# A change to a kernel

A Trainium2 kernel in raw Bass. Each change is traced through the code before it is run; then its result is given, and at the end why.

## The inputs

From the reference program:

~~~python
D_MODEL = 1024
BATCH = 1
SEQ = 256
DEPTH = 2
N_MIXERS = 2
N_Q_HEADS = 8
N_KV_HEADS = 2
HEAD_DIM = D_MODEL // N_Q_HEADS
Q_PER_KV = N_Q_HEADS // N_KV_HEADS
ROT_DIM = HEAD_DIM // 4
ROPE_THETA = 500000.0
WINDOW = 128
BLOCK = 128
D_RNN = 3 * D_MODEL // 2
N_RNN_BLOCKS = 16
RNN_BLOCK_W = D_RNN // N_RNN_BLOCKS
CONV_W = 4
CONV_LEFT = 2
LRU_C = 8.0
D_FF = 4 * D_MODEL
DN_ALPHA = (2.0 * DEPTH) ** 0.25
DN_BETA = (8.0 * DEPTH) ** -0.25
LN_EPS = 1e-5
ADA_INIT = 0.5
N_ATTN_LAYERS = (DEPTH + N_MIXERS - 1) // N_MIXERS
N_RNN_LAYERS = DEPTH // N_MIXERS
DEPTH_2 = 1
GRID_W = 64
CTX_LEN = 256
D_HY = D_MODEL // 4
D_HG = D_MODEL // 2
D_FN = D_MODEL // 4
D_MIX = D_HY + D_HG + D_FN
HY_ORDER = 2
HY_SHORT_CONV = 3
HY_BANDS = 16
HY_EMB_DIM = 1 + 2 * HY_BANDS
HY_FILTER_HIDDEN = 64
HY_DECAY_TARGET = 1e-2
HY_FAST_DECAY_PCT = 0.3
HY_SLOW_DECAY_PCT = 1.5
D_HY_PROJ = (HY_ORDER + 1) * D_HY
HG_HEAD_DIM = 128
HG_HEADS = D_HG // HG_HEAD_DIM
HG_CHUNK = 64
FN_GROUPS = 4
def setup_inputs(seed=0):
    out = dict(first_inputs(seed))
    for name, value in second_inputs(seed + 1).items():
        if name != "x":
            out[name + "_2"] = value
    return out
def setup_inputs(seed=0):
    import zlib
    import numpy as np
    out = dict(_drawn_inputs(seed))
    spreads = {}
    factors = {'attn_sinks': 8.0,
     'rnn_conv_b': 3.234,
     'rnn_b_a': 31.35,
     'rnn_b_x': 27.615,
     'ctx_2': 25.58,
     'c_ctx_2': 8.0,
     'hy_conv_b_2': 4.297,
     'hy_filt_b1_2': 2.976,
     'hy_filt_b2_2': 2.761,
     'hy_bias_2': 2.977,
     'hg_norm_g_2': 2.816,
     'fn_b_2': 8.0,
     'fn_norm_g_2': 2.697,
     'hy_filt_freq_2': 2.799,
     'hy_norm_g_2': 4.267}
    for name, (base, spread) in spreads.items():
        noise = np.random.default_rng([zlib.crc32(name.encode()), seed]).standard_normal(out[name].shape)
        drawn = base * np.exp(spread * noise) if base else spread * noise
        out[name] = __import__('jax').numpy.asarray(drawn.astype(out[name].dtype))
    for name, factor in factors.items():
        out[name] = (out[name] * factor).astype(out[name].dtype)
    return out
~~~

## The kernel

This version passes the check below. Parts that the changes do not touch are left out, as marked.

~~~python
import collections
import math
import numpy as np
import concourse.bass as bass
from concourse import mybir
F32 = mybir.dt.float32
F32R = mybir.dt.float32r
U32 = mybir.dt.uint32
I32 = mybir.dt.int32
ALU = mybir.AluOpType
ACT = mybir.ActivationFunctionType
AX = mybir.AxisListType.X
D, S, P = 1024, 256, 128
# ... lines 14 to 16 left out
NE = 16
# ... lines 18 to 22 left out
RING = 6
# ... lines 24 to 28 left out
def _cols(spec):
    at, out = 0, {}
    for name, n in spec:
        out[name] = (at, at + n)
        at += n
    return out, at
# ... lines 35 to 41 left out
T2COL, T2N = _cols([("dc", 512), ("ds", 512), ("ic", 512), ("is", 512), ("flc", 512), ("fls", 512),
                    ("fcc", 128), ("fcs", 128), ("lmask", 1024), ("iota", 16), ("zf", 256), ("decf", 512), ("decb", 512)])
W_QKV, W_ATT, W_MLP0, W_RNN, W_MLP1, W_IN2, W_OUT2, W_MOE, W_END = 0, 12, 20, 84, 132, 196, 224, 232, 424
# ... lines 45 to 48 left out
RNN_AT = {key: W_RNN + n for n, key in enumerate(RNN_SEQ)}
A2_TURNS = ((0,), (1, 12), (2,), (3, 13), (4, 14), (5, 15), (6, 7), ())
A2_ORDER = [8, 9, 10, 11] + [c for turn in A2_TURNS for c in turn] + list(range(16, 24))
ADA_COL = [2 * j for j in range(48)] + [96 + 2 * j for j in A2_ORDER]
POOL_PIECES = (1, 6, 11)
MOD_FIRST, MOD_LN0, MOD_LN1, MOD_LN2, MOD_CTX, MOD_POS, MOD_MOE = range(7)
MOE_SEQ = [(0, "g", n) for n in range(4)] + [(0, "u", n) for n in range(4)]
# ... lines 56 to 61 stand in the diff
    mlp = "ww" + "wawaww" * 8
    pieces = lambda chunks: "".join(2 * c for c in chunks)
    order = pieces("a" * 8 + "w" * 6 + "a" * 8 + "wa" * 4 + mlp)
    for b in range(NB):
        order += "aa" + "ww" * (b < 14) + "w" * (b >= 3)
    mlp = "ww" + "".join("w" + "a" * (len(turn) > 0) + "w" + "a" * (len(turn) > 1) + "ww" for turn in A2_TURNS)
# ... lines 68 to 70 left out
    for piece in range(2 * N_CHUNKS):
        kind = "p" if piece in POOL_PIECES else order[piece]
        out.append((kind, n[kind]))
        n[kind] += 1
    assert n["w"] == W_END
    return out
STREAM = stream_order()
# ... lines 78 to 96 stand in the diff
    act dve pool
    lam_abs lam_exp silu_c silu_c2 silu_cc ones
    t2 x_high x_low x_add x_next
    qk_out rope_mm rope_ps qk v_out score_mm sc smax exp prob pt_mm pt pv_mm ot
    mean_mm xc sq var_mm root
    relu relu2 h_high h_low
    xp gt xcv gate_mm gate_ps gates ti_read tl scan gelu y_gated
    f_sig sin_mm sin_arg sin filt_mm hs kf_mm kf v_val kc kct_mm kct st_mm st
    q_sig q_out zp g_sig g_out fz conv_done
# ... lines 106 to 112 stand in the diff
        self.nc = nc
        self.total = 53208
        self.base = (nc.sbuf_base + 31) // 32 * 32
        self.at = 0
        view, rounded, place = self.view, self.rounded, self.place
        PS = self.PS = nc.alloc_psum_tensor("ps", [P, 8, 512], F32)
        kt = lambda ap, n=KT: ap.rearrange("p (k t) -> p k t", k=n)
        self.kt = kt
        self.ring = view("ring", place(RING * HALF), RING * HALF)
        self.WH = rounded("w_high", place(SLOTS * HALF), SLOTS * HALF)
        self.WL = rounded("w_low", place(SLOTS * HALF), SLOTS * HALF)
        self.X = kt(view("x", place(2048), 2048))
        aT1, aT2, aC = place(2048), place(2048), place(2048)
        self.T1, self.T2 = kt(view("t_one", aT1, 2048)), kt(view("t_two", aT2, 2048))
        self.CB = view("cond", aC, 2048).rearrange("p (a n) -> p a n", a=2)
        self.MOD = view("mod", place(160), 160)
        self.PAR = view("par", place(PN), PN)
        self.RPAR = view("rpar", place(RN), RN, BW)
        self.ident = view("ident", place(P), P)
        self.ONES = view("ones", place(P), P)
        aM = place(384)
        self.MISC = view("misc", aM, 384)
        self.RS = view("rs", place(512), 512)
        aKF = place(2048)
        self.KF = view("kf", aKF, 2048)
        place(P)
        aX, aXL = place(4096), place(4096)
        self.XH = rounded("x_high", aX, 4096).rearrange("p (s k t) -> p s k t", s=2, k=KT)
        self.XL = rounded("x_low", aXL, 4096).rearrange("p (s k t) -> p s k t", s=2, k=KT)
        aB = self.at
# ... lines 143 to 151 left out
        self.ada_halves = [view("ada_half", aT1 + 1024 * j, 1024) for j in range(2)]
# ... lines 153 to 160 left out
        self.H1 = tuple(rounded("h1_" + n, aB + m * 1024, 1024).rearrange("p (a n) -> p a n", a=2) for m, n in enumerate(("high", "low")))
# ... lines 162 to 171 left out
        self.GT, self.Y = pbt("gt", aB, 4096, NB), pbt("y", aT1, 4096, NB)
# ... lines 173 to 188 left out
        self.HS = view("hs", aT1, 1024).rearrange("p (o b c) -> p o b c", o=2, b=2)
        self.HD = view("hd", aT1 + 1024, 1024).rearrange("p (o b c) -> p o b c", o=2, b=2)
# ... lines 191 to 208 left out
        self.QKP = ((self.QP, self.KP), (view("qp", aT1 + 512, 1024), view("kp", aTab2 + T2COL["decf"][0], 1024)))
# ... lines 210 to 214 left out
        self.ONEHOT = view("onehot", aB + 7168, 2 * CAP).rearrange("p (b s) -> p b s", b=2)
        self.SCAT = view("scat", aB + 8448, 1280).rearrange("p (i t) -> p i t", i=5)
        self.ROUT = view("rout", aB + 9728, 1024)
        self.MTAB = view("moe_tab", aB + 10752, MN)
        self.SGe, self.HE = (view(n, aX + 5120 + m * 1024, 1024).rearrange("p (a n) -> p a n", a=2) for m, n in enumerate(("sge", "he")))
# ... lines 220 to 225 stand in the diff
        return a
    def view(self, name, a, n, p=P):
        assert a + n <= self.total
        lo = a // 8 * 8
        return self.nc.alloc_sbuf_tensor_at(f"{name}_{lo}_{n}", [p, a + n - lo], F32, offset=self.base + 4 * lo)[:, a - lo:]
# ... lines 231 to 244 left out
    def piece(self, c):
# ... lines 246 to 252 left out
class Order:
    def __init__(self, engine, own):
        self.engine, self.own, self.sem, self.counts = engine, own, None, {}
    def __call__(self, op, *a, inc=None, **k):
        if self.sem is not None:
            self.engine.wait_ge(self.sem, self.counts[self.sem])
        self.sem = inc or self.own
        self.counts[self.sem] = self.counts.get(self.sem, 0) + 1
        return op(*a, **k).then_inc(self.sem, 1)
def load_program(nc, m, s, arrived, stream, moe, outT):
    sp = nc.sync
    groups = {}
    for c in range(2 * N_CHUNKS):
        if c >= RING:
            kind, n = STREAM[c - RING]
            if kind == "w" and WHOLE[n]:
                sp.wait_ge(s.used, n + 1)
            elif kind == "w":
                sp.wait_ge(s.w_low, split_upto(n + 1))
            elif kind == "a":
                sp.wait_ge(s.ada, n + 1)
            else:
                sp.wait_ge(s.ada_pool, n + 1)
        if c < N_STATIC:
            sp.dma_start(m.piece(c), stream[c]).then_inc(arrived[c % RING], 16)
            continue
# ... lines 279 to 289 stand in the diff
        sp.dma_start(outT[:, 4 * half:4 * half + 4, :], m.X[:, 4 * half:4 * half + 4, :]).then_inc(s.out, 16)
    sp.wait_ge(s.out, 32)
def tensor_program(nc, m, s, arrived):
    pe, PS = nc.tensor, m.PS
    def mm(out, stationary, moving, start, stop):
        return pe.matmul(out, stationary, moving, start=start, stop=stop, skip_group_check=True)
    def mm3(out, left, right, start, stop):
        mm(out, left[0], right[0], start, False)
        mm(out, left[0], right[1], False, False)
        return mm(out, left[1], right[0], False, stop)
    def weight(w, lo, n=P, p=P):
        return m.high(w, lo, n, p), m.low(w, lo, n, p)
    def pair(hl, *ix):
        return hl[0][ix], hl[1][ix]
    def out_tile(w, out, src, x_low=None, order=range(KT)):
        pe.wait_ge(s.w_low, split_upto(w + 1))
        for k in order:
            if x_low is not None and k % 2 == 0:
                pe.wait_ge(s.x_low, x_low + k // 2)
            ins = mm3(out, weight(w, k * P), pair(src, slice(None), k), k == order[0], k == order[-1])
        ins.then_inc(s.used, 1)
    def whole(w):
        c = W_AT[w]
        pe.wait_ge(arrived[c % RING], 16 * (c // RING + 1))
        return m.piece(c)
    def second_product(w, src_half, first, p=P):
        pe.wait_ge(s.w_low, split_upto(w + 1))
        for k in range(KT):
            ins = mm3(PS[:, 4 + k // 2, (k % 2) * 256:(k % 2 + 1) * 256], weight(w, k * P, P, p), src_half, first and k % 2 == 0, False)
        ins.then_inc(s.used, 1)
    XIN = (m.XH[:, 0], m.XL[:, 0])
    pe.wait_ge(s.ones, 1)
    for n2 in range(5):
        bank = n2 % 2
        if n2 >= 2:
            pe.wait_ge(s.qk_out, n2 - 1)
        for j in range(2):
            out_tile(W_QKV + 2 * n2 + j, PS[:, bank, j * 256:(j + 1) * 256], XIN, x_splits(MOD_FIRST) + 1 if n2 == 0 and j == 0 else None)
# ... lines 328 to 332 left out
        mm(PS[0:32, 2 + bank, :], m.tab("roper", 32), m.QK[0:32, 2 * n2:2 * n2 + 2, :], True, True).then_inc(s.rope_mm, 1)
    pe.wait_ge(s.qk_out, 5)
    for half in range(2):
        w = W_QKV + 10 + half
        pe.wait_ge(s.w_low, split_upto(w + 1))
        for b in range(2):
            for k in range(4):
                kk = 4 * half + k
                ins = mm3(PS[:, b, 0:256], pair(XIN, slice(None), kk, slice(b * P, (b + 1) * P)), weight(w, k * 256, 256), kk == 0, kk == KT - 1)
        ins.then_inc(s.used, 1)
# ... lines 343 to 373 left out
    def project(w0, src, order=range(KT), there=None):
        for n2 in range(4):
            for j in range(2):
                w = w0 + 2 * n2 + j
                out = PS[:, 4 + n2, j * 256:(j + 1) * 256]
                if there is None or w > w0:
                    out_tile(w, out, src, None, order)
                    continue
                pe.wait_ge(s.w_low, split_upto(w + 1))
                for k in order:
                    pe.wait_ge(s.mix_low, there[k])
                    ins = mm3(out, weight(w, k * P), pair(src, slice(None), k), k == order[0], k == order[-1])
                ins.then_inc(s.used, 1)
    pe.wait_ge(s.ot, 4)
    for n in range(KT):
        piece = whole(W_ATT + n)
        for k in range(KT):
            ins = mm(PS[:, 4 + n // 2, (n % 2) * 256:(n % 2 + 1) * 256], piece[:, k * P:(k + 1) * P], m.OT[:, k, :], k == 0, k == KT - 1)
        ins.then_inc(s.used, 1)
    def layer_norm(r):
        for k in range(KT):
            pe.wait_ge(s.x_add, 8 * r + k + 1)
# ... lines 396 to 408 left out
    def mlp(w0, t0, turns, x_low):
        for i in range(turns):
# ... lines 411 to 416 left out
            for a in range(2):
                pe.wait_ge(s.h_low, 2 * t + a + 1)
                for j in range(2):
                    second_product(w0 + 8 * i + 4 + 2 * a + j, pair(m.H1, slice(None), a, slice(j * 256, (j + 1) * 256)), t % 8 == 0 and a == 0 and j == 0)
# ... lines 421 to 423 left out
    def z_of(b):
        bank = b % 2
        if b >= 2:
            pe.wait_ge(s.gt, b - 1)
        for j in range(2):
            piece = whole(RNN_AT["z", b, j])
# ... lines 430 to 433 left out
            ins.then_inc(s.used, 1)
# ... lines 435 to 445 left out
    def out_of(b):
        piece = whole(RNN_AT["o", b, 0])
# ... lines 448 to 450 left out
        ins.then_inc(s.used, 1)
# ... lines 452 to 490 left out
    for t in range(8):
        bank = t % 4
# ... lines 493 to 500 left out
        ins.then_inc(s.used, 1)
# ... lines 502 to 504 left out
    for half in range(4):
# ... lines 506 to 512 left out
        ins.then_inc(s.used, 1)
# ... lines 514 to 529 left out
        ins = pe.transpose(PS[:, 4 + n // 4, (n % 4) * P:(n % 4 + 1) * P], m.KC[:, n // 2, (n % 2) * P:(n % 2 + 1) * P], m.ident)
# ... lines 531 to 544 left out
    def levels():
# ... lines 546 to 577 left out
        for half in range(2):
            ins = mm(PS[:, 6 + half, :], m.ONES, m.QP[:, half * 512:(half + 1) * 512], True, True)
        ins.then_inc(s.sum_mm, 1)
        yield
    def hyena_and_fourier():
        for o in range(2):
# ... lines 584 to 596 left out
            for r, tb in enumerate(("dc", "ds")):
# ... lines 598 to 604 left out
            for n in range(2):
                for r, tb in enumerate(("ic", "is")):
# ... lines 607 to 615 left out
        for b in range(2):
            for n in range(2):
                for r, tb in enumerate(("fcc", "fcs")):
# ... lines 619 to 623 left out
        for n in range(2):
            for r, tb in enumerate(("flc", "fls")):
# ... lines 626 to 648 left out
    for b in range(2):
        for k in range(KT):
            ins = mm(PS[:, 4 + b, 0:NE], m.T2[:, k, b * P:(b + 1) * P], m.par("rw", k * NE, NE), k == 0, k == KT - 1)
# ... lines 652 to 673 left out
        ins = mm(PS[:, 2, b * P:(b + 1) * P], m.ONES, m.DIAG[:, b, :], True, True)
# ... lines 675 to 680 left out
    def other_tokens():
        for k in range(KT):
            pe.wait_ge(s.xg_low, 4 if k < 4 else k + 1)
            for b in range(2):
                ins = mm(PS[:, 4 + k % 4, 0:CAP - 256], m.XT[:, b, k * P:(k + 1) * P], m.ONEHOT[:, b, 256:CAP], b == 0, b == 1)
            ins.then_inc(s.xg_mm, 1)
    def hidden(p, kind, n):
        w = MOE_AT[p, kind, n]
        pe.wait_ge(s.w_low, split_upto(w + 1))
        for a, tile in enumerate(tiles_of(p)):
# ... lines 691 to 706 stand in the diff
            pe.wait_ge(s.cw, 1)
        for n in range(4):
            hidden(p, "u", n)
    def turn(p):
        for a in range(len(tiles_of(p))):
            pe.wait_ge(s.h, tiles_upto(p - 1) + a + 1)
            for k in range(4):
# ... lines 714 to 749 stand in the diff
    for r in range(4):
        scatter(3, r)
    square_sums(SQ_END, m.MEAN, m.T2, KT)
def scalar_program(nc, m, s, arrived, cvec, par, rpar, xT, tab, ident_d, gw, ctxT, posT, tab2, fpar, moe_tab):
    act, PS = nc.scalar, m.PS
    op = Order(act, s.act)
    split = [0]
    def A(out, in_, func, inc=None, **k):
        op(act.activation, out, in_, func, inc=inc, **k)
    def high_upto(w):
        while split[0] < split_upto(min(w, W_END)):
            n = SPLIT[split[0]]
            c = W_AT[n]
            act.wait_ge(arrived[c % RING], 16 * (c // RING + 1))
            if split[0] >= SLOTS:
                act.wait_ge(s.used, SPLIT[split[0] - SLOTS] + 1)
            A(m.high(n), m.piece(c), ACT.Copy, s.w_high)
            split[0] += 1
# ... lines 768 to 774 left out
    A(m.CB[:, 0, :], m.CB[:, 0, :], ACT.Silu, s.silu_c)
# ... lines 776 to 778 left out
    for n, piece in enumerate(POOL_PIECES):
        half = m.ada_halves[n % 2]
        act.wait_ge(s.ada_pool, n + 1)
        A(half, half, ACT.Copy, s.ada_half, accum_out=m.MOD[:, piece:piece + 1])
    act.wait_ge(s.in_par, 16)
    def modulated(n, s_=0):
        for p in range(4):
            act.wait_ge(s.t2, 4 * n + p + 1)
            A(m.XH[:, s_, 2 * p:2 * p + 2, :], m.T2[:, 2 * p:2 * p + 2, :], ACT.Copy, s.x_high)
# ... lines 788 to 794 left out
        A(dst, src, ACT.Sqrt, s.root, scale=scale, bias=m.par(eps))
    modulated(MOD_FIRST)
    high_upto(4)
    for n2 in range(5):
        high_upto(min(W_QKV + 2 * n2 + 5, W_ATT))
        act.wait_ge(s.used, W_QKV + 2 * n2 + 2)
        A(m.QK[:, 2 * n2:2 * n2 + 2, :], PS[:, n2 % 2, :].rearrange("p (n t) -> p n t", n=2), ACT.Copy, s.qk_out)
    high_upto(W_ATT)
    act.wait_ge(s.in_c2, 16)
    A(m.CB[:, 1, :], m.CB[:, 1, :], ACT.Silu, s.silu_c2)
    act.wait_ge(s.used, W_ATT)
    A(m.VT, PS[:, 0:2, 0:256], ACT.Copy, s.v_out)
# ... lines 807 to 814 left out
    def attend(n):
        g, b = batches[n]
        act.wait_ge(s.pt_mm, n + 1)
        A(m.PT[:, n % 2, :, :, :], PS[:, 6:8, :].rearrange("p b (h k q) -> p (b h) k q", h=2, k=2), ACT.Copy, s.pt)
        act.wait_ge(s.pv_mm, n + 1)
        A(m.OT[:, 4 * g:4 * g + 4, b * P:(b + 1) * P], PS[:, n, :].rearrange("p (h q) -> p h q", h=4), ACT.Copy, s.ot)
# ... lines 821 to 825 left out
    high_upto(W_MLP0 + 4)
    def mlp(w0, t0, turns):
        for i in range(turns):
            t, w = t0 + i, w0 + 8 * i
            high_upto(w + 5)
            for a in range(2):
                act.wait_ge(s.used, w + 2 * a + 2)
# ... lines 833 to 836 left out
                A(m.H1[0][:, a, :], m.R2[:, a, :], ACT.Copy, s.h_high)
                high_upto(w + 7)
            high_upto(w + 12)
# ... lines 840 to 846 left out
    def z_of(b):
        bank = b % 2
        act.wait_ge(s.used, RNN_AT["z", b, 1] + 1)
# ... lines 850 to 853 left out
        A(m.XP[:, bank, 2:258], PS[0:BW, bank, 0:256], ACT.Copy)
        A(m.GT[:, b, :], PS[0:BW, bank, 256:512], ACT.Copy, s.gt)
    def gates_of(b):
        g, j, par = (b // 2) % 2, b % 2, b % 2
        act.wait_ge(s.gate_mm, b + 1)
        for d in range(2):
# ... lines 860 to 867 left out
            A(m.AA[:, g, j, d, :], m.TA[:, par, d, :], ACT.Exp, s.gates if d else None, scale=m.cs2[:, cc:cc + 1], bias=m.cs2[:, cc:cc + 1])
    def scan_pair(gi):
        g, pair = gi % 2, slice(2 * gi, 2 * gi + 2)
        A(m.TL[:, g, :, :, :], m.TL[:, g, :, :, :], ACT.Sqrt, s.tl, scale=0.25)
        A(m.GT[:, pair, :], m.GT[:, pair, :], ACT.Gelu_apprx_tanh, s.gelu)
# ... lines 873 to 892 left out
    def rms_rows(src, n, sq, norm, eps_count, ready, sums=None):
        for k in range(0, n, 2):
            if ready is not None:
                act.wait_ge(ready[0], ready[1] + k * ready[2] // 2)
            A(sq[:, k:k + 2, :], src[:, k:k + 2, :], ACT.Square, s.sq)
        root(eps_count, m.RSTD, m.VAR if sums is None else sums, 1.0 / norm, "eps6")
# ... lines 899 to 912 left out
    def filters(step):
# ... lines 914 to 917 left out
        elif step >= 6:
            o = step - 6
            for r in range(2):
                act.wait_ge(s.kf_mm, 2 * o + r + 1)
                A(m.KFv[:, o, r, :, :], PS[:, 4 + 2 * o + r, :].rearrange("p (f c) -> p f c", f=2), ACT.Copy, s.kf)
    filters_after = {1: (0,), 2: (1,), 3: (2,), 4: (3,), 5: (4, 5), 6: (6, 7)}
    for t in range(8):
        high_upto(W_IN2 + t + 4)
        act.wait_ge(s.used, W_IN2 + t + 1)
        A(m.Fg[:, t, :], PS[:, t % 4, :], ACT.Sigmoid, s.f_sig)
        for step in filters_after.get(t, ()):
            filters(step)
    high_upto(W_IN2 + 15)
    act.wait_ge(s.used, W_IN2 + 12)
    for b in range(4):
        A(m.Vv[:, b, :], PS[:, 4 + b, :], ACT.Copy, s.v_val)
    w = W_IN2 + 12
    for n in range(2):
        high_upto(w + 2 * n + 5)
        act.wait_ge(s.used, w + 2 * n + 2)
        A(m.SG[:, n, :], PS[:, n, :], ACT.Sigmoid, s.q_sig)
    for n in range(3):
        high_upto(w + 4 + 2 * n + 5)
        act.wait_ge(s.used, w + 4 + 2 * n + 2)
        A(m.ZP[:, 2 * n:2 * n + 2, 1:257], PS[:, 2 + n % 2, :].rearrange("p (n t) -> p n t", n=2), ACT.Copy, s.zp)
    act.wait_ge(s.kct_mm, 1)
    for b in range(4):
        A(m.KCT[:, 4 * b:4 * b + 4, :], PS[:, 4 + b, :].rearrange("p (n d) -> p n d", n=4), ACT.Copy, s.kct)
    act.wait_ge(s.st_mm, 1)
    A(m.ST[:, :, :], PS[:, 4:6, :].rearrange("p b (n v) -> p (b n) v", n=4), ACT.Copy, s.st)
    for n in range(2):
        high_upto(w + 10 + 2 * n + 5)
        act.wait_ge(s.used, w + 10 + 2 * n + 2)
        act.wait_ge(s.q_out, 2)
        A(m.SG[:, n, :], PS[:, n, :], ACT.Sigmoid, s.g_sig)
    high_upto(W_OUT2 + 4)
    act.wait_ge(s.used, W_OUT2)
    A(m.FZ[:, :, :], PS[:, 3, :].rearrange("p (n t) -> p n t", n=2), ACT.Copy, s.fz)
    h4 = lambda ap: ap.rearrange("p (h t) -> p h t", h=4)
    A(h4(m.PF), m.Fg[:, 0:4, 0:S], ACT.Copy, s.pf_set)
    act.wait_ge(s.sb_set, 1)
    A(h4(m.SBk), m.Fg[:, 4:8, 0:S], ACT.Copy, s.pf_set)
    def levels():
# ... lines 961 to 973 left out
        for h in range(4):
            act.wait_ge(s.out_copy, 2 + h)
            A(m.MXS[0][:, 2 + h:3 + h, :], m.T1[:, 2 + h:3 + h, :], ACT.Copy, s.mix_high)
    def hyena_and_fourier():
        for o in range(2):
# ... lines 979 to 981 left out
            A(m.VT2[:, :, :], PS[:, 0, :].rearrange("p (b c) -> p b c", b=2), ACT.Copy, s.vt2)
# ... lines 983 to 991 left out
        for r in range(2):
            A(m.FA[:, r, :], PS[:, r, :], ACT.Copy, s.fa)
# ... lines 994 to 996 left out
        A(m.FY[:, :, :], PS[:, 2, :].rearrange("p (n t) -> p n t", n=2), ACT.Copy, s.fy)
# ... lines 998 to 1008 left out
    A(m.MXS[0][:, 0:2, :], m.T1[:, 0:2, :], ACT.Copy, s.mix_high)
    A(m.MXS[0][:, 6:8, :], m.T1[:, 6:8, :], ACT.Copy, s.mix_high)
    high_upto(W_MOE)
    rms_rows(m.X, KT, m.T2, D, 9, (s.x_add, 34, 2))
# ... lines 1013 to 1015 left out
    for b in range(2):
        A(PR[:, b, :], PS[:, 4 + b, 0:NE], ACT.Exp, s.rexp, bias=st[:, b:b + 1], accum_out=st[:, 2 + b:3 + b])
    for b in range(2):
        act.wait_ge(s.xt_mm, b + 1)
        A(m.XT[:, b, :], PS[:, 2 * b:2 * b + 2, :].rearrange("p c n -> p (c n)"), ACT.Copy, s.xt)
    for r in range(4):
        act.wait_ge(s.xg_mm, r + 1)
        A(m.XGH[:, 2 * r:2 * r + 2, 0:256], PS[:, 4 + r, :].rearrange("p (k s) -> p k s", k=2), ACT.Copy, s.xg_high)
        high_upto(W_MOE + r + 1)
# ... lines 1025 to 1041 stand in the diff
    for k in range(KT):
# ... lines 1043 to 1059 stand in the diff
    op = Order(pool, s.pool)
    op(pool.memset, m.ONES, 1.0, inc=s.ones)
    pool.wait_ge(s.silu_c, 1)
    for n, c in enumerate(POOL_PIECES):
        pool.wait_ge(arrived[c % RING], 16 * (c // RING + 1))
        if n >= 2:
            pool.wait_ge(s.ada_half, n - 1)
        op(pool.tensor_tensor, m.ada_halves[n % 2], m.piece(c), m.CB[:, 0, :], ALU.mult, inc=s.ada_pool)
# ... lines 1068 to 1078 left out
    pool.wait_ge(s.used, W_OUT2)
# ... lines 1080 to 1082 left out
    op(pool.memset, m.PBk, 1.0, inc=s.pb_set)
# ... lines 1084 to 1093 left out
        op(pool.tensor_tensor, right(kp), right(m.KBx), right(m.PBk), ALU.mult, inc=s.kp)
def vector_program(nc, m, s, arrived):
    vv, PS = nc.vector, m.PS
    op = Order(vv, s.dve)
    low, ada = [0], [0]
    def low_upto(w):
        while low[0] < split_upto(min(w, W_END)):
            n = SPLIT[low[0]]
            vv.wait_ge(s.w_high, low[0] + 1)
            op(vv.tensor_tensor, m.low(n), m.piece(W_AT[n]), m.high(n).bitcast(F32), ALU.subtract, inc=s.w_low)
            low[0] += 1
    def modulation(junk, conds=((0, 0),), only=range(2), last=True):
        for j in only:
            c = ADA_AT[2 * ada[0] + j]
            vv.wait_ge(arrived[c % RING], 16 * (c // RING + 1))
            for n, (v, off) in enumerate(conds):
                col = ADA_COL[ada[0]] + off + j
                op(vv.tensor_tensor_reduce, junk, m.piece(c), m.CB[:, v, :], 1.0, 0.0, ALU.mult, ALU.add, m.MOD[:, col:col + 1],
# ... lines 1112 to 1114 left out
    def bias(a, n, name, j):
        op(vv.tensor_tensor, m.MOD[:, a:a + n], m.MOD[:, a:a + n], m.par(name, j, n), ALU.add)
# ... lines 1117 to 1122 left out
    def low_part(n, p, s_):
        vv.wait_ge(s.x_high, x_splits(n) + p + 1)
        k = slice(2 * p, 2 * p + 2)
        op(vv.tensor_tensor, m.XL[:, s_, k, :], m.T2[:, k, :], m.XH[:, s_, k, :].bitcast(F32), ALU.subtract, inc=s.x_low)
    def add_branch(n, y, g):
        op(vv.scalar_tensor_tensor, m.X[:, n, :], y, g, m.X[:, n, :], ALU.mult, ALU.add, inc=s.x_add)
    def project(w0, gcols):
        for n2 in range(4):
            low_upto(min(w0 + 2 * n2 + 5, W_MOE))
            vv.wait_ge(s.used, w0 + 2 * n2 + 2)
            for j in range(2):
                n = 2 * n2 + j
                add_branch(n, PS[:, 4 + n2, j * 256:(j + 1) * 256], gcols[:, n:n + 1])
    def evacuate(w_end, gcols):
        vv.wait_ge(s.used, w_end)
        for n in range(KT):
            add_branch(n, PS[:, 4 + n // 2, (n % 2) * 256:(n % 2 + 1) * 256], gcols[:, n:n + 1])
# ... lines 1140 to 1142 left out
    def layer_norm(r, n_root, scale, shift, nxt_alpha):
# ... lines 1144 to 1147 left out
        for k in range(0, KT, 2):
            op(vv.tensor_tensor, m.T1[:, k:k + 2, :], m.X[:, k:k + 2, :], mean.unsqueeze(1).broadcast_to([P, 2, S]), ALU.subtract, inc=s.xc)
# ... lines 1150 to 1152 left out
        if scale is not None:
            op(vv.tensor_scalar, combo[:, 40:48], m.MOD[:, scale:scale + 8], 1.0, None, ALU.add)
            op(vv.tensor_tensor, gm, lg, combo[:, 40:48], ALU.mult)
            op(vv.tensor_tensor, bm, lb, combo[:, 40:48], ALU.mult)
            op(vv.tensor_tensor, bm, bm, m.MOD[:, shift:shift + 8], ALU.add)
# ... lines 1158 to 1160 left out
        if scale is not None:
# ... lines 1162 to 1167 left out
    def modulate_norm(n, xnorm, gname, shift, scale, s_=0):
        sc2 = m.combo[:, 0:8]
        op(vv.tensor_scalar, sc2, m.MOD[:, scale:scale + 8], 1.0, None, ALU.add)
        op(vv.tensor_tensor, sc2, sc2, m.par(gname, 0, 8), ALU.mult)
        return modulated(n, xnorm, sc2, m.MOD[:, shift:shift + 8], s_)
# ... lines 1173 to 1176 left out
    op(vv.tensor_tensor, t1, t0, lam, ALU.min, inc=s.lam_abs)
# ... lines 1178 to 1195 left out
        modulation(m.junk, only=[n for n in range(2) if 2 * j + n not in POOL_PIECES])
# ... lines 1197 to 1212 left out
        op(vv.tensor_tensor, qk, qk, rt, ALU.add, inc=s.qk)
# ... lines 1214 to 1245 left out
    for n2 in range(4):
        modulation(m.junk)
        vv.wait_ge(s.used, W_ATT + 2 * n2 + 2)
# ... lines 1249 to 1252 left out
    def conditions():
        col = ADA_COL[ada[0]]
# ... lines 1255 to 1299 left out
    def gates_of(b):
        g, j = (b // 2) % 2, b % 2
        AA, W2 = m.AA[:, g, j, :, :], m.W2[:, g, j, :, :]
        vv.wait_ge(s.gates, b + 1)
        op(vv.scalar_tensor_tensor, W2, m.TI[:, j, :, :], 1.0, m.XCV[:, b % 4, :].unsqueeze(1).broadcast_to([BW, 2, S]), ALU.add, ALU.mult, inc=s.ti_read)
        op(vv.scalar_tensor_tensor, W2, AA, 1.0, W2, ALU.add, ALU.mult)
    def scan_pair(gi):
# ... lines 1307 to 1312 left out
        pair = slice(2 * gi, 2 * gi + 2)
# ... lines 1314 to 1400 left out
    def context(step):
        if step == 0:
            vv.wait_ge(s.used, W_IN2 + 12)
# ... lines 1404 to 1436 left out
    vv.wait_ge(s.used, W_OUT2)
# ... lines 1438 to 1455 left out
    def levels():
# ... lines 1457 to 1482 left out
        op(vv.tensor_tensor, m.KP, m.Q, m.SBk, ALU.mult, inc=s.out_q)
# ... lines 1484 to 1489 left out
        for h in range(4):
            hs = slice(h * S, (h + 1) * S)
# ... lines 1492 to 1494 left out
            to_output(h + 1, slice(2 + h, 3 + h))
    def hyena_and_fourier():
        for o in range(2):
# ... lines 1498 to 1506 left out
            op(vv.tensor_tensor, m.YSp[:, 0, :], m.M1, m.M2, ALU.subtract)
# ... lines 1508 to 1535 left out
    to_output(5, slice(0, 2))
    to_output(6, slice(6, 8))
    bias(128, 16, "ada_b2", 32)
    project(W_OUT2, m.MOD[:, 112:120])
    rms_rows(9, m.X[:, :, :], m.T1[:, :, :])
    modulate_norm(MOD_MOE, m.T1, "n2g", 120, 128)
    ROUT = m.ROUT
# ... lines 1543 to 1547 left out
    def first_max(val, n, onehot, top, tmp, inc=None):
# ... lines 1549 to 1553 left out
        op(vv.tensor_tensor, onehot, tmp, top.unsqueeze(2).broadcast_to([P, 2, n]), ALU.is_equal, inc=inc)
    vv.wait_ge(s.rlogit, 1)
    op(vv.tensor_reduce, st[:, 0:2], PS[:, 4:6, 0:NE], AX, ALU.max)
# ... lines 1557 to 1559 left out
    op(vv.tensor_tensor, PR, PR, st[:, 4:6].unsqueeze(2).broadcast_to([P, 2, NE]), ALU.mult)
    op(vv.tensor_tensor, SE, PR, m.par("rb", 0, 16).unsqueeze(1).broadcast_to([P, 2, NE]), ALU.add)
    g4 = ROUT[:, 64:96].rearrange("p (g e) -> p g e", e=4)
    pairs = [(g4[:, :, 0:4:2], g4[:, :, 1:4:2]), (g4[:, :, 0:2], g4[:, :, 2:4]), (g4[:, :, 0:2], g4[:, :, 3:1:-1])]
    for j, (one, two) in enumerate(pairs):
        op(vv.tensor_tensor, GT2, one, two, ALU.add)
# ... lines 1566 to 1581 left out
    op(vv.scalar_tensor_tensor, key, PS[:, 6, 0:4], 4.0, iota4, ALU.mult, ALU.subtract)
# ... lines 1583 to 1588 left out
    place = ROUT[:, 832:840].rearrange("p (b g) -> p b g", b=2)
    op(vv.scalar_tensor_tensor, base, rank, 1.0, rank, ALU.min, ALU.add)
    op(vv.scalar_tensor_tensor, place, base.unsqueeze(1).broadcast_to([P, 2, 4]), float(P), PS[:, 6, 4:12].rearrange("p (b g) -> p b g", b=2), ALU.mult, ALU.add)
    op(vv.tensor_tensor, place, place, GO, ALU.mult)
    op(vv.tensor_reduce, dest, place, AX, ALU.add)
# ... lines 1594 to 1597 left out
    first_max(ML, NE, EX, st[:, 34:36], TM)
    op(vv.scalar_tensor_tensor, ML, EX, -3e30, ML, ALU.mult, ALU.add)
    first_max(ML, NE, E2, st[:, 36:38], TM)
# ... lines 1601 to 1604 left out
    op(vv.tensor_tensor, EX, EX, st[:, 40:42].unsqueeze(2).broadcast_to([P, 2, NE]), ALU.mult)
    for b in range(2):
        op(vv.tensor_reduce, ROUT[:, 848 + 4 * b:852 + 4 * b], EX[:, b, :].rearrange("p (g j) -> p j g", g=4), AX, ALU.add, inc=s.comb_w if b else None)
    for r in range(4):
        vv.wait_ge(s.xg_high, r + 1)
        op(vv.tensor_tensor, m.XGL[:, 2 * r:2 * r + 2, 0:256], PS[:, 4 + r, :].rearrange("p (k s) -> p k s", k=2), m.XGH[:, 2 * r:2 * r + 2, 0:256].bitcast(F32), ALU.subtract, inc=s.xg_low)
        low_upto(W_MOE + r + 1)
    vv.wait_ge(s.db_mm, 1)
    for i in range(5):
        op(vv.tensor_scalar, m.SCAT[:, i, :], PS[:, 2, 0:256], m.mtab("mine")[:, i:i + 1], None, ALU.is_equal, inc=s.scat)
# ... lines 1615 to 1660 stand in the diff
    for k in range(KT):
        op(vv.tensor_scalar, m.X[:, k, :], m.T1[:, k, :], m.par("fing", k), None, ALU.mult, inc=s.final)
def build(nc, stream, xT, ctxT, posT, cvec, par, rpar, fpar, ident_d, tab, tab2, moe_tab, gw, moe, outT):
    m = Mem(nc)
    s = Sems(*[nc.alloc_semaphore(n) for n in Sems._fields])
# ... lines 1666 to 1671 left out
def tables():
# ... lines 1673 to 1698 left out
    blk = lambda m: m.reshape(2, P, S).transpose(1, 0, 2).reshape(P, 512)
    out["dc"], out["ds"] = blk(np.cos(th)), blk(np.sin(th))
    out["ic"], out["is"] = blk(np.cos(th).T / 256.0), blk(np.sin(th).T / 256.0)
    fl = 2 * np.pi * (np.outer(t, t) % S) / S
    out["flc"], out["fls"] = blk(np.cos(fl) / 16.0), blk(np.sin(fl) / 16.0)
# ... lines 1704 to 1709 left out
    out["decf"] = blk(dec)
    decb = dec.copy()
    decb[0] = 0.0
    out["decb"] = blk(decb)
# ... lines 1714 to 1732 left out
def kernel(**inputs):
    import concourse.bacc as bacc
    from concourse.bass_utils import run_bass_kernel_spmd as run
    I = {k: np.asarray(v) for k, v in inputs.items()}
# ... lines 1737 to 1764 left out
    rnn = np.stack([rnn_in[b, j] if kind == "z" else rnn_out[b] for kind, b, j in RNN_SEQ])
# ... lines 1766 to 1770 left out
    for e in range(NE):
# ... lines 1772 to 1778 left out
    stream = np.stack([weights[n] if kind == "w" else next(adas) for kind, n in STREAM[:N_STATIC]])
# ... lines 1780 to 1785 left out
    par = {"ada_b": cols(I["ada_b"]), "ada_b2": cols(I["ada_b_2"]), "ln_g": cols(I["ln_g"]), "ln_b": cols(I["ln_b"]),
# ... lines 1787 to 1790 left out
           "rw": I["router_w_2"].reshape(KT, P, NE).transpose(1, 0, 2).reshape(P, KT * NE),
# ... lines 1792 to 1807 left out
~~~

## The check

Each version is built for the chip and then run in the instruction-level simulator with its race detector on. The run must end, and the outputs must be finite and agree with the reference within bounds. A version can fail by a data race, a semaphore race, a deadlock, NaN or inf, wrong values, a read of memory that it has not written, or a refusal by the build. The simulator fills memory that was never written with NaN and refuses most reads of bytes that still belong to an earlier tile.

## Change 1, to the kernel above

~~~diff
--- before.py
+++ after.py
@@ -56,6 +56,9 @@
 for _p in range(16):
     MOE_SEQ += [(q, kind, n) for q, kind in ((_p + 1, "g"), (_p, "d"), (_p + 1, "u")) if q < 16 for n in range(4)]
 MOE_AT = {key: W_MOE + n for n, key in enumerate(MOE_SEQ)}
+EXPERTS = ((0, 0), (1, 0), (1, 1), (1, 2), (0, 1), (1, 3), (2, 0), (2, 1), (0, 2), (2, 2), (2, 3), (3, 0), (0, 3), (3, 1), (3, 2), (3, 3))
+SCATTERS = {7: 1, 12: 2, 14: 0}
+SCATTER_ORDER = (1, 2, 0, 3)
 MCOL, MN = _cols([("tri", 128), ("slot", CAP), ("mine", 5)])
 SQ_LN, SQ_CTX, SQ_POS, SQ_HY, SQ_FN, SQ_MOE, SQ_END = (0, 4, 8, 16), 12, 20, 24, 25, 26, 30
 def stream_order():
@@ -78,19 +81,22 @@
 W_AT = [c for c, (kind, _) in enumerate(STREAM) if kind == "w"]
 ADA_AT = [c for c, (kind, _) in enumerate(STREAM) if kind != "w"]
 WHOLE = [W_ATT <= w < W_MLP0 or W_RNN <= w < W_MLP1 for w in range(W_END)]
+for _p in range(16):
+    WHOLE[MOE_AT[_p, "d", 3]] = EXPERTS[_p][0] > 0
 SPLIT = [w for w in range(W_END) if not WHOLE[w]]
 def x_splits(n):
     return 4 * (n - (n > MOD_LN1))
 def split_upto(w):
     return w - sum(WHOLE[:w])
 X_MOE = 40
-Y_BANK = (4, 4, 6, 4)
 def tiles_of(p):
-    return (0, 1) if p < 4 else (p // 4 + 1,)
+    return group_tiles(EXPERTS[p][0])
+def group_tiles(i):
+    return (0, 1) if i == 0 else (i + 1,)
+def singles_upto(p):
+    return sum(EXPERTS[q][0] > 0 for q in range(p + 1))
 def tiles_upto(p):
     return sum(len(tiles_of(q)) for q in range(p + 1))
-def y_at(i):
-    return 0 if i == 0 else i % 2
 Sems = collections.namedtuple("Sems", """
     x_pos in_rnn in_c in_par in_x in_att in_c2 in_cc in_gw in_late in_filt in_sel out
     w_high w_low used ada ada_pool ada_half
@@ -106,7 +112,7 @@
     pf_set sb_set pb_set kp qp level_mm level_upd picked out_q out_mm out_sq out_copy sum_mm out_rt mix_high mix_low
     hy_tr vt2 dft_mm dft inv_mm yv mixed fa_mm fa fl_mm fy fn_mm fnz
     rlogit rmax rexp go cnt order onehot diag comb_w cw_mm cw db_mm scat xt_mm xt xg_mm xg_high xg_low
-    sig silu h ht_mm e_high e_low y_out sc_mm final
+    silu h ht_mm e_high e_whole e_low y_out y_add sc_mm final
 """)
 class Mem:
     def __init__(self, nc):
@@ -220,6 +226,7 @@
         self.HB = tuple(rounded("he_" + n, a, 1024).rearrange("p (a k s) -> p a k s", a=2, k=4) for n, a in (("high", aX + 7168), ("low", aC)))
         self.DIAG = view("diag", aC + 1024, 256).rearrange("p (b t) -> p b t", b=2)
         self.YE = view("y_experts", aKF, 2048).rearrange("p (a d) -> p a d", a=2)
+        self.HW, self.YS = view("he_whole", aT1, 128), view("y_single", aT1 + 1024, 1024)
     def place(self, n):
         a = self.at
         self.at += n
@@ -279,11 +286,11 @@
         place, kind, n = MOE_SEQ[c - N_STATIC]
         if c == N_STATIC:
             sp.wait_ge(s.order, 1)
-        if place % 4 == 0 and (kind, n) == ("g", 0):
-            i = place // 4
+        i, j = EXPERTS[place]
+        if j == 0 and (kind, n) == ("g", 0):
             groups[i] = nc.values_load(m.ROUT[0:1, 824 + i:825 + i].bitcast(I32), engines=[mybir.EngineType.SP], min_val=0, max_val=NG - 1,
                                        skip_runtime_bounds_check_because="the vector engine clamps it to 0 to 3")
-        row = groups[place // 4] * 48 + (12 * (place % 4) + 4 * "gud".index(kind) + n)
+        row = groups[i] * 48 + (12 * j + 4 * "gud".index(kind) + n)
         sp.dma_start(m.piece(c), moe[row]).then_inc(arrived[c % RING], 16)
     for half in range(2):
         sp.wait_ge(s.final, 4 * half + 4)
@@ -691,16 +698,23 @@
             for k in (2 * n, 2 * n + 1):
                 if p == 0 and kind == "g" and a == 0 and k % 2 == 0:
                     pe.wait_ge(s.xg_low, n + 1)
+                if p == 1 and kind == "g":
+                    pe.wait_ge(s.xg_low, 4 + k + 1)
                 slots = slice(tile * P, (tile + 1) * P)
                 ins = mm3(PS[:, (0 if kind == "g" else 2) + a, :], (m.XGH[:, k, slots], m.XGL[:, k, slots]), weight(w, (k % 2) * 512, 512), k == 0, k == KT - 1)
         ins.then_inc(s.used, 1)
     def gate(p, first, last):
         if first == 0 and p > 0:
             pe.wait_ge(s.silu, tiles_upto(p - 1))
+            if EXPERTS[p][0] == 0:
+                if p == 4:
+                    pe.wait_ge(s.y_out, 2)
+                else:
+                    pe.wait_ge(s.y_add, p // 2 - 2)
         for n in range(first, last):
             hidden(p, "g", n)
-            if p >= 5 and p % 4 == 1:
-                scatter(p // 4 - 1, n)
+            if p in SCATTERS:
+                scatter(SCATTERS[p], n)
     def up(p):
         if p == 0:
             pe.wait_ge(s.scat, 5)
@@ -714,36 +728,57 @@
                 ins = pe.transpose(PS[:, 2 + a, k * P:(k + 1) * P], m.HE[:, a, k * P:(k + 1) * P], m.ident)
             ins.then_inc(s.ht_mm, 1)
     def down(p):
-        i, j = p // 4, p % 4
-        if j == 0 and i > 0:
-            pe.wait_ge(s.y_out, (0, 2, 2, 3)[i])
+        i, j = EXPERTS[p]
+        if j == 0 and i >= 2:
+            pe.wait_ge(s.y_out, i + 1)
         for n in range(4):
             w = MOE_AT[p, "d", n]
+            if i > 0 and n == 3:
+                piece = whole(w)
+                pe.wait_ge(s.e_whole, singles_upto(p))
+                for half in range(2):
+                    ins = mm(PS[:, 4 + half, :], m.HW, piece[:, half * 512:(half + 1) * 512], False, j == 3)
+                ins.then_inc(s.used, 1)
+                continue
             pe.wait_ge(s.w_low, split_upto(w + 1))
             for a in range(len(tiles_of(p))):
                 if n == 0:
                     pe.wait_ge(s.e_low, tiles_upto(p - 1) + a + 1)
                 for half in range(2):
-                    ins = mm3(PS[:, Y_BANK[i] + 2 * a + half, :], pair(m.HB, slice(None), a, n), weight(w, half * 512, 512), j == 0 and n == 0, j == 3 and n == 3)
+                    if i == 0:
+                        bank, start, stop = (6 + half, 1 + 2 * half)[a], n == 0, n == 3
+                    else:
+                        bank, start, stop = 4 + half, j == 0 and n == 0, False
+                    ins = mm3(PS[:, bank, :], pair(m.HB, slice(None), a, n), weight(w, half * 512, 512), start, stop)
             ins.then_inc(s.used, 1)
     def scatter(i, r):
-        tiles = tiles_of(4 * i)
-        pe.wait_ge(s.y_out, i + 2)
-        if r >= 2 or i > 0:
-            pe.wait_ge(s.x_add, X_MOE + 8 * i + 2 * (r - 2) + 2)
+        at = SCATTER_ORDER.index(i)
+        if i == 0:
+            pe.wait_ge(s.y_add, 6)
+        else:
+            pe.wait_ge(s.y_out, i + 2)
+            if i < 3:
+                pe.wait_ge(s.y_add, 2 * i)
+        if r >= 2 or at > 0:
+            pe.wait_ge(s.x_add, X_MOE + 8 * at + 2 * (r - 2) + 2)
         for d in (2 * r, 2 * r + 1):
-            for a, tile in enumerate(tiles):
-                ins = mm(PS[:, 1 + 2 * (r % 2), (d % 2) * 256:(d % 2 + 1) * 256], m.YE[:, y_at(i) + a, d * P:(d + 1) * P], m.SCAT[:, tile, :], a == 0, a == len(tiles) - 1)
+            out, blk = PS[:, 6 + r % 2, (d % 2) * 256:(d % 2 + 1) * 256], slice(d * P, (d + 1) * P)
+            if i == 0:
+                mm(out, m.YE[:, 0, blk], m.SCAT[:, 0, :], True, False)
+                ins = mm(out, m.YE[:, 1, blk], m.SCAT[:, 1, :], False, True)
+            else:
+                ins = mm(out, m.YS[:, blk], m.SCAT[:, i + 1, :], True, True)
         ins.then_inc(s.sc_mm, 1)
     gate(0, 0, 4)
     up(0)
     other_tokens()
     for p in range(NE):
         if p < NE - 1:
-            gate(p + 1, 0, 1)
+            head = 1 if EXPERTS[p + 1][0] == 0 else 2
+            gate(p + 1, 0, head)
         turn(p)
         if p < NE - 1:
-            gate(p + 1, 1, 4)
+            gate(p + 1, head, 4)
         down(p)
         if p < NE - 1:
             up(p + 1)
@@ -1025,17 +1060,27 @@
     def signs(p):
         for a in range(len(tiles_of(p))):
             act.wait_ge(s.used, MOE_AT[p, "g", 3] + 1)
-            A(m.SGe[:, a, :], PS[:, a, :], ACT.Sigmoid, s.sig)
+            if p > 0:
+                act.wait_ge(s.h, tiles_upto(p - 1))
+            A(m.SGe[:, a, :], PS[:, a, :], ACT.Silu, s.silu)
     def turned(p):
+        quarters = 4 if EXPERTS[p][0] == 0 else 3
         for a in range(len(tiles_of(p))):
             act.wait_ge(s.ht_mm, tiles_upto(p - 1) + a + 1)
-            A(m.HB[0][:, a, :, :], PS[:, 2 + a, :].rearrange("p (k s) -> p k s", k=4), ACT.Copy, s.e_high)
-    def results(i):
-        act.wait_ge(s.used, MOE_AT[4 * i + 3, "d", 3] + 1)
-        if i >= 2:
-            act.wait_ge(s.sc_mm, 4 * (i - 1))
-        for a in range(len(tiles_of(4 * i))):
-            A(m.YE[:, y_at(i) + a, :], PS[:, Y_BANK[i] + 2 * a:Y_BANK[i] + 2 * a + 2, :].rearrange("p c n -> p (c n)"), ACT.Copy, s.y_out)
+            A(m.HB[0][:, a, 0:quarters, :], PS[:, 2 + a, 0:quarters * P].rearrange("p (k s) -> p k s", k=quarters), ACT.Copy, s.e_high)
+        if quarters == 3:
+            A(m.HW, PS[:, 2, 3 * P:4 * P], ACT.Copy, s.e_whole)
+    def results(p):
+        i, j = EXPERTS[p]
+        if (i, j) == (0, 0):
+            act.wait_ge(s.used, MOE_AT[p, "d", 3] + 1)
+            A(m.YE[:, 0, :], PS[:, 6:8, :].rearrange("p c n -> p (c n)"), ACT.Copy, s.y_out)
+            A(m.YE[:, 1, :].rearrange("p (c n) -> p c n", c=2), PS[:, 1:4:2, :], ACT.Copy, s.y_out)
+        elif i > 0 and j == 3:
+            act.wait_ge(s.used, MOE_AT[p, "d", 3] + 1)
+            if i >= 2:
+                act.wait_ge(s.sc_mm, 4 * (i - 1))
+            A(m.YS, PS[:, 4:6, :].rearrange("p c n -> p (c n)"), ACT.Copy, s.y_out)
     high_upto(W_MOE + 8)
     signs(0)
     high_upto(W_MOE + 12)
@@ -1043,17 +1088,14 @@
         act.wait_ge(s.xg_mm, 4 + k + 1)
         A(m.XGH[:, k, 256:CAP], PS[:, 4 + k % 4, 0:CAP - 256], ACT.Copy, s.xg_high)
     for p in range(NE):
-        w = MOE_AT.get((p + 1, "g", 0), W_END)
-        high_upto(w + (5 if p < 4 else 3))
+        w = MOE_AT[p, "d", 0] - 4
+        high_upto(w + 5)
         turned(p)
         if p < NE - 1:
-            high_upto(w + (8 if p < 4 else 6))
+            high_upto(w + 8)
             signs(p + 1)
-            high_upto(w + 10)
-        if p % 4 == 3:
-            results(p // 4)
-        if p < 4:
-            high_upto(w + 12)
+        high_upto(w + 12)
+        results(p)
     rms_rows(m.X, KT, m.T2, D, 10, (s.x_add, X_MOE + 26, 2), m.MEAN)
 def pool_program(nc, m, s, arrived):
     pool = nc.gpsimd
@@ -1615,46 +1657,57 @@
     vv.wait_ge(s.cw_mm, 1)
     CW = ROUT[:, 864:884]
     op(vv.tensor_copy, CW, PS[:, 3, 0:20], inc=s.cw)
-    def gates(p):
-        for a in range(len(tiles_of(p))):
-            vv.wait_ge(s.sig, tiles_upto(p - 1) + a + 1)
-            op(vv.tensor_tensor, m.SGe[:, a, :], m.SGe[:, a, :], PS[:, a, :], ALU.mult, inc=s.silu)
     def products(p):
         vv.wait_ge(s.used, MOE_AT[p, "u", 3] + 1)
         for a, tile in enumerate(tiles_of(p)):
-            op(vv.scalar_tensor_tensor, m.HE[:, a, :], m.SGe[:, a, :], CW[:, 4 * tile + p % 4:4 * tile + p % 4 + 1], PS[:, 2 + a, :], ALU.mult, ALU.mult, inc=s.h)
+            vv.wait_ge(s.silu, tiles_upto(p - 1) + a + 1)
+            if p > 0:
+                vv.wait_ge(s.ht_mm, tiles_upto(p - 1))
+            col = 4 * tile + EXPERTS[p][1]
+            op(vv.scalar_tensor_tensor, m.HE[:, a, :], m.SGe[:, a, :], CW[:, col:col + 1], PS[:, 2 + a, :], ALU.mult, ALU.mult, inc=s.h)
     def turned(p):
+        quarters = 4 if EXPERTS[p][0] == 0 else 3
         for a in range(len(tiles_of(p))):
             vv.wait_ge(s.e_high, tiles_upto(p - 1) + a + 1)
-            op(vv.tensor_tensor, m.HB[1][:, a, :, :], PS[:, 2 + a, :].rearrange("p (k s) -> p k s", k=4), m.HB[0][:, a, :, :].bitcast(F32), ALU.subtract, inc=s.e_low)
+            op(vv.tensor_tensor, m.HB[1][:, a, 0:quarters, :], PS[:, 2 + a, 0:quarters * P].rearrange("p (k s) -> p k s", k=quarters),
+               m.HB[0][:, a, 0:quarters, :].bitcast(F32), ALU.subtract, inc=s.e_low)
+    def sums(p):
+        if EXPERTS[p][0] == 0 and EXPERTS[p][1] > 0:
+            vv.wait_ge(s.used, MOE_AT[p, "d", 3] + 1)
+            vv.wait_ge(s.y_out, 2)
+            op(vv.tensor_tensor, m.YE[:, 0, :], m.YE[:, 0, :], PS[:, 6:8, :].rearrange("p c n -> p (c n)"), ALU.add, inc=s.y_add)
+            two = m.YE[:, 1, :].rearrange("p (c n) -> p c n", c=2)
+            op(vv.tensor_tensor, two, two, PS[:, 1:4:2, :], ALU.add, inc=s.y_add)
     def results(i, r):
-        vv.wait_ge(s.sc_mm, 4 * i + r + 1)
+        vv.wait_ge(s.sc_mm, 4 * SCATTER_ORDER.index(i) + r + 1)
         for d in (2 * r, 2 * r + 1):
-            add_branch(d, PS[:, 1 + 2 * (r % 2), (d % 2) * 256:(d % 2 + 1) * 256], m.MOD[:, 136 + d:137 + d])
-    low_upto(W_MOE + 8)
-    gates(0)
+            add_branch(d, PS[:, 6 + r % 2, (d % 2) * 256:(d % 2 + 1) * 256], m.MOD[:, 136 + d:137 + d])
     low_upto(W_MOE + 12)
     products(0)
     for k in range(KT):
         vv.wait_ge(s.xg_high, 4 + k + 1)
         op(vv.tensor_tensor, m.XGL[:, k, 256:CAP], PS[:, 4 + k % 4, 0:CAP - 256], m.XGH[:, k, 256:CAP].bitcast(F32), ALU.subtract, inc=s.xg_low)
     for p in range(NE):
-        w = MOE_AT.get((p + 1, "g", 0), W_END)
+        w = MOE_AT[p, "d", 0] - 4
+        back = SCATTERS.get(p + 1)
         if p > 0:
-            low_upto(w + (4 if p < 4 else 1))
+            low_upto(w + 3)
             products(p)
-        low_upto(w + (5 if p < 4 else 3))
+        low_upto(w + 4)
+        if back is not None:
+            results(back, 0)
+        low_upto(w + 5)
+        if back is not None:
+            results(back, 1)
         turned(p)
-        if p < NE - 1:
-            for r in range(4):
-                low_upto(w + 3 + r)
-                if p >= 4 and p % 4 == 0:
-                    results(p // 4 - 1, r)
-            if p < 4:
-                low_upto(w + 8)
-            gates(p + 1)
-            if p < 4:
-                low_upto(w + 12)
+        low_upto(w + 6)
+        if back is not None:
+            results(back, 2)
+        low_upto(w + 7)
+        if back is not None:
+            results(back, 3)
+        low_upto(w + 12)
+        sums(p)
     for r in range(4):
         results(3, r)
     rms_rows(10, m.X[:, :, :], m.T1[:, :, :])
~~~

### Trace

1. Hunks in order:
 - EXPERTS, SCATTERS and SCATTER_ORDER interleave group 0 with groups 1 to 3.
 - WHOLE gains d3 of single-tile experts.
 - Tile helpers are rewritten. Sems drop `sig` and add `e_whole`, `y_add`.
 - HW (aT1, 128 floats) and YS (aT1+1024, 1024 floats) are added.
 - The load row uses (i, j).
 - PE: new `xg_low` wait, y waits in `gate`, `down` on banks 6, 7, 1, 3 (group 0) or 4, 5, `scatter` on banks 6, 7, heads of 1 or 2.
 - ACT: Silu direct, split `turned`, `results`.
 - DVE: `gates` removed, `sums` added, reordered loop.

2. Loads. Places with j == 0 are 0, 1, 6, 11, so `groups[0..3]` are each set before later use (place 4 uses `groups[0]`). Row `groups[i]*48 + 12*j + ...` keeps the old form. MOE_SEQ order is g(p+1), d(p), u(p+1). PE runs gate(p+1), down(p), up(p+1) with one `used` each, so whole d3's `used >= n+1` names the right event. Ring reuse: with w = d(p)0 − 4, d3 is place w+7 and its slot returns at w+13, after down(p). No cycle.

3. The whole path. For i > 0, n == 3, PE waits for `arrived` inside `whole`, then `e_whole >= singles_upto(p)`. p=1 needs 1, p=5 needs 4 (p=1,2,3,5), p=15 needs 12. ACT posts one per single. HW is [128,128] from columns 384:512, the k=3 quarter, and `piece[:, half*512:...]` is that weight quarter. `start` is False and the bank was opened at n=0 of j=0; `stop` comes at j=3. Both operands are plain fp32 from SBUF, as in the OT product. HW rewritten at p is behind `ht_mm` of p, a later PE instruction than the old HW reads, and matmuls complete in program order.

4. Do group 0's y banks collide with gate and up? down(0) writes bank 1, read by Silu before `h`, and bank 3, read by `turned` up to `e_low`; PE waits for both. Experts 1 to 3 touch banks 0, 2, 4, 5. gate(4) rewrites bank 1 after `y_out >= 2`. gate(8) waits `y_add` 8//2−2 = 2, gate(12) waits 4; sums(4) and sums(8) post exactly 2 and 4. down(4) needs banks 6, 7 free, and the same `y_out` 2 covers it. `other_tokens` used 4 to 7; its last DVE reads precede turned(0), hence `e_low`. Covered.

5. Scatter on banks 6, 7. scatter(1) at gate(7): `y_out` 3 and `y_add` 2. scatter(2) at gate(12): 4 and 4. scatter(0) at gate(14): `y_add` 6 from sums(12). scatter(3): `y_out` 5. `x_add` for at=3, r=0 is X_MOE+22, just the previous r=2's results; r=1 gives +24. down(12) rewrites 6, 7 after `e_low` of 12, and DVE finished results(2, 3) in iteration 11 before that. down(8) likewise follows results(1, 3).

6. YS. ACT rewrites it for i=2 after `sc_mm >= 4`, i=3 after 8; SCATTER_ORDER puts group 1 at 1 to 4 and group 2 at 5 to 8, so those are the right readers. Banks 4, 5: down(6) waits `y_out` 3, down(11) waits 4. Both are posted by `results` in the preceding ACT iteration.

7. Deadlock at p=11: EXPERTS[12] is in group 0, so the head is 1, yet DVE calls `results(2, 1)` before `turned(11)` and needs `sc_mm` 6. That scatter stands in gate(12, 1, 4), behind turn(11). turn(11) waits only `h`, posted by products(11) earlier. hidden(12,g,1) needs a low part that `low_upto(w+3)` already made. scatter(2,1) needs X_MOE+8, complete since group 1. PE therefore reaches it and DVE moves on. r=2 needs X_MOE+10, posted by results(2,0). For p=6 and p=13 the heads are 2, so r=1 is before the turn.

8. Split queue. SLOTS is left out. With four slots the high of d(p)0 needs g(p+1)0 used, inside either head. u(p+1)3 needs d2 or d3 of p, and down(p) depends on `e_low`/`e_whole`, both sent before `high_upto(w+12)`. At p=15, w+8 is W_END and `min` caps it. At p=0, w = W_MOE+8 and the preloads end at W_MOE+12. Heads of 2 need g(p+1)1 low, within `low_upto(w+3)`. Nothing circular.

9. Removed `gates`. Its wait on `sig` and its read of bank 0 go with it; ACT now posts `silu` itself, PE waits it before the next gate, and products waits it. SGe overwrite: ACT waits `h >= tiles_upto(p-1)`. HE overwrite: DVE waits `ht_mm`. A head now writes bank 0 before turn(p), after `silu` of p. The CW column 4*tile + j equals the old one.

10. Do T1's new tenants overlap live data? XT, XGH and XGL placements are left out. HW first appears after turn(1), behind `other_tokens` on PE, so XT is dead. XGH's 8*640 = 5120 floats would fit before SGe at aX+5120; XGL's place is not shown. The final `rms_rows` writes T1 after results(3,3), which has `sc_mm` 16.

11. gate(1) reads XGH columns 256:384 one by one with `xg_low >= 4+k+1`; later gates follow in PE order. DVE posts those before iteration 0. This closes the early head.

12. Bank 2 for singles. ACT posts `e_high` after quarters 0 to 2, then reads quarter 3 of bank 2 into HW; DVE waits only `e_high` and reads quarters 0 to 2 of bank 2. Are these two reads ordered? No printed line orders them. The Trainium skill's PSUM page says that ScalarE and VectorE reads together in one bank and quadrant raise a collision on silicon. As memory accesses, though, both are reads of disjoint columns with no writer: PE rewrites bank 2 in up(p+1), after both `e_low` and `e_whole`. Whether the simulator's detector reports read against read is not settled by anything printed.

13. Legality. `products` and `sums` have one PSUM tensor input each. The strided banks 1:4:2 match [P, 2, 512]. Silu is already used on the conditions. GpSimd is untouched.

14. Weighing: counts, bank reuse and buffer reuse all close. The one open place is the read-read overlap in bank 2, possible for twelve experts. It cannot change data in a plain memory model, and only a bank-conflict check on reads would report it. The riskiest new access otherwise is down's write to banks 1 and 3, closed by `e_low` and by the `y_out`/`y_add` waits in `gate`. The expectation is a pass, with a bank conflict as the main alternative.

Verdict before the run: it passes the check (chance of passing: 75 in 100).

### Result

The version failed with a data race.

~~~text
PsumBankConflict: PSUM bank conflict (core 0): DVE READ(ps) and the earlier Activation READ(ps) both use PSUM bank 2, partitions 0-31, and nothing orders them: the earlier instruction is Activation instruction #631 and engine DVE is only synchronized with Activation instructions through #630.
Prior Instruction I-4566 : ACT Activation wait:S[e_high]>=3 out=[dt.float32@he_whole_16384_128_152_set:[[128, 128], [1, 128]]] in=[dt.float32@ps_set+1408:[[4096, 128], [1, 128]], 0, 1, 0] func=ActivationFunctionType.Copy  update:S[e_whole]++1
Current Instruction I-8223 : DVE TensorTensor wait:S[w_low]>=201 out=[dt.float32r@he_low_149_set:[[1024, 128], [1, 384]]] in=[dt.float32@ps_set+1024:[[4096, 128], [1, 384]], dt.float32@he_high_148_set:[[1024, 128], [1, 384]]] op=AluOpType.subtract  update:S[e_low]++1
~~~

## Trying a fix

Step 12 found this overlap: at expert 1, Activation #631 copies bank 2's last quarter into `HW`, while the subtraction into `HB[1]` knows Activation only through #630, the `e_high` copy. The repair tried here makes the vector engine wait for that expert's `e_whole` as well.

~~~diff
--- before.py
+++ after.py
@@ -1670,4 +1670,6 @@
         for a in range(len(tiles_of(p))):
             vv.wait_ge(s.e_high, tiles_upto(p - 1) + a + 1)
+            if quarters == 3:
+                vv.wait_ge(s.e_whole, singles_upto(p))
             op(vv.tensor_tensor, m.HB[1][:, a, 0:quarters, :], PS[:, 2 + a, 0:quarters * P].rearrange("p (k s) -> p k s", k=quarters),
                m.HB[0][:, a, 0:quarters, :].bitcast(F32), ALU.subtract, inc=s.e_low)
~~~

Each single-tile expert posts one `e_whole`, and `singles_upto(p)` is 1 at expert 1 and 12 at expert 15, so both Activation reads of bank 2 end before the subtraction. Activation posts it straight after `e_high` without needing `e_low`, so no cycle arises. The remaining risk is a later fault in the parts not reached, such as the scatters on banks 6 and 7 or a left-out placement; their printed counts close, so a pass is expected. Chance of passing: 85 in 100.

The patched version passed the check.

The run confirms that waiting for `e_whole` orders the two reads, and nothing further was reported; the patched version was not run on a chip. The patch cures the fault at its source. It gives up only the overlap of the copy into `HW` with the subtraction, which was the fault itself. Issuing the `HW` copy before the `e_high` copy is another place: `e_high` would then cover both reads.

## Why change 1 failed

The deciding rule comes from the Trainium skill's PSUM page: two engines may not be in one bank and quadrant at once, reads against reads and disjoint columns included. Before the change, ACT emptied each bank in `turned` with one copy, and DVE waited for that copy's `e_high`.

A chip would be harmed too if the reads overlap: that page reports `PSUM_COLLISION`, status 1004 and mostly wrong data for colliding readers.

The trace in hindsight. Step 12 found the exact pair and its lack of order, then let it go: "As memory accesses, though, both are reads of disjoint columns with no writer", and "is not settled by anything printed". The second remark is true of the printed check, which does not say how its detector treats two reads; the result shows that it reports them. The first does not excuse the pair, because the PSUM page that the step itself cites counts such reads as a collision. The test to apply was bank and quadrant plus an ordering edge, and `e_high` gives none for a copy issued after it.

Step 14's "It cannot change data in a plain memory model" holds only for that model, not for the chip that the page describes.

Step 13 checked the strided `PS[:, 1:4:2, :]` only for its shape. The patched version keeps that form in ACT's copy and in DVE's add, and it passed. The recounted values in steps 3, 4, 5 and 7 hold.

To carry over. When two engines access one PSUM bank and quadrant, reads included, check that a chain of waits orders each access of the one against each access of the other. Splitting one engine's evacuation in two, as here, makes a new pair to check. Disjoint columns and the absence of a writer do not close it.
